# A change to a kernel

A Trainium2 kernel in Tile. Each change is traced through the code before it is run; then its result is given, and at the end why.

## The inputs

From the reference program:

~~~python
D_MODEL = 1024
BATCH = 1
SEQ = 256
DEPTH = 2
DIFF_QK_DIM = 64
DIFF_V_DIM = 2 * DIFF_QK_DIM
N_DIFF_HEADS = (D_MODEL // 2) // DIFF_V_DIM
DIFF_WIDTH = N_DIFF_HEADS * DIFF_V_DIM
SG_GROUP_DIM = 128
N_SG_GROUPS = (D_MODEL // 2) // SG_GROUP_DIM
SG_WIDTH = N_SG_GROUPS * SG_GROUP_DIM
MIX_WIDTH = DIFF_WIDTH + SG_WIDTH
CHUNK = 128
QK_COLS = N_DIFF_HEADS * 2 * DIFF_QK_DIM
IN_COLS = 2 * QK_COLS + DIFF_WIDTH + 2 * SG_WIDTH
ROPE_THETA = 10000.0
Q_BLOCK = 128
N_EXPERT_GROUPS = 4
EXPERTS_PER_GROUP = 8
N_EXPERTS = N_EXPERT_GROUPS * EXPERTS_PER_GROUP
TOP_K_IN_GROUP = 2
D_EXPERT = 512
DEEPNORM_ALPHA = (2.0 * DEPTH) ** 0.25
DEEPNORM_BETA = (8.0 * DEPTH) ** -0.25
LN_EPS = 1e-5
ADA_SCALE = 0.1
kernel_name = "hymba_diffattn_sgmlp_hmoe_deepnorm"
~~~

The reference program's inputs, by name, type and shape:

~~~text
x: float32 [1, 256, 1024]
c: float32 [1, 1024]
w_ada: float32 [2, 1024, 6144]
b_ada: float32 [2, 6144]
w_in: float32 [2, 1024, 2560]
lambda_q1: float32 [2, 64]
lambda_k1: float32 [2, 64]
lambda_q2: float32 [2, 64]
lambda_k2: float32 [2, 64]
subln_g: float32 [2, 128]
sg_ln_g: float32 [2, 4, 128]
sg_ln_b: float32 [2, 4, 128]
w_spatial: float32 [2, 4, 128, 128]
b_spatial: float32 [2, 4, 128]
w_out: float32 [2, 1024, 1024]
ln1_g: float32 [2, 1024]
ln1_b: float32 [2, 1024]
w_group: float32 [2, 1024, 4]
b_group: float32 [2, 4]
w_router: float32 [2, 4, 1024, 8]
b_router: float32 [2, 4, 8]
w_gate: float32 [2, 32, 1024, 512]
w_up: float32 [2, 32, 1024, 512]
w_down: float32 [2, 32, 512, 1024]
ln2_g: float32 [2, 1024]
ln2_b: float32 [2, 1024]
~~~

## The kernel

This version passes the check below. Parts that the changes do not touch are left out, as marked.

~~~python
import math
from contextlib import ExitStack
import concourse.bass as bass
import concourse.tile as tile
from concourse import mybir
from concourse._compat import with_exitstack
F32 = mybir.dt.float32
BF16 = mybir.dt.bfloat16
I32 = mybir.dt.int32
AF = mybir.ActivationFunctionType
ALU = mybir.AluOpType
AX = mybir.AxisListType
PSUM = bass.MemoryType.PSUM
P = 128
SLOTS = 64
RING = 18
FIXED = 4
WIDE = 8
EPS = 1e-5
LNEXP = "natural_log_exp_and_others"
OFF = 1024.0
@with_exitstack
def kernel_body(
    ctx: ExitStack,
    tc: tile.TileContext,
    x, c, w_ada, b_ada, w_in, lambda_q1, lambda_k1, lambda_q2, lambda_k2, subln_g,
    sg_ln_g, sg_ln_b, w_spatial, b_spatial, w_out, ln1_g, ln1_b, w_group, b_group,
    w_router, b_router, w_gate, w_up, w_down, ln2_g, ln2_b, rope_cos, rope_sin,
    out,
):
    nc = tc.nc
    V, S, G, T = nc.vector, nc.scalar, nc.gpsimd, nc.tensor
    L = w_in.shape[0]
    D = x.shape[2]
    NT = x.shape[1]
    NTC = NT // P
    KD = D // P
    DE = w_gate.shape[3]
    KF = DE // P
    NE = w_gate.shape[1]
    NG = w_group.shape[2]
    EG = NE // NG
    NR = NE - FIXED
    UNITS = [[(p0 + j, 64 * j, 64) for j in range(2)] for p0 in range(0, FIXED + WIDE, 2)]
    FOURS = [[(p0 + j, 32 * j, 32) for j in range(4)] for p0 in range(FIXED + WIDE, NE, 4)]
    UNITS += FOURS[:-2] + [FOURS[-1], FOURS[-2]]
    NU = len(UNITS)
    NQ = (NU + 1) // 2
    H = 4
    ALPHA = (2.0 * L) ** 0.25
    HALF = D // 2
    ctx.enter_context(tc.manual_schedule())
    ring = ctx.enter_context(tc.tile_pool(name="ring", bufs=1))
    const = ctx.enter_context(tc.tile_pool(name="const", bufs=1))
    small_pool = ctx.enter_context(tc.tile_pool(name="small", bufs=1))
    TWO = ("mx", "smx", "sgst", "bnst", "mv", "rs", "nm", "attss", "attrs", "adaraw",
           "rs_vln", "rs_yln", "rs_tln", "rs_vat", "rs_yat", "rs_tat")
    class small:
        @staticmethod
        def tile(shape, dt, tag, name):
            return small_pool.tile(shape, dt, tag=tag, name=name, bufs=2 if tag in TWO else 1)
    rows = ctx.enter_context(tc.tile_pool(name="rows", bufs=1))
    pa = ctx.enter_context(tc.tile_pool(name="pa", bufs=2, space=PSUM))
    py = ctx.enter_context(tc.tile_pool(name="py", bufs=4, space=PSUM))
    pm = ctx.enter_context(tc.tile_pool(name="pm", bufs=2, space=PSUM))
    stream = []
    def add(key, src):
        stream.append((key, src))
    def add_k(keys_srcs, halves=(0, 1)):
        for hf in halves:
            for key, w in keys_srcs:
                add(key + (hf,), w.rearrange("(p k) f -> p k f", k=KD)[:, 4 * hf:4 * hf + 4, :])
    ADA_COLS = {"s1": (0, 2048), "g1": (2048, 3072), "s2": (3072, 5120), "g2": (5120, 6144)}
    def add_ada(l, part, ks):
        c0, c1 = ADA_COLS[part]
        n = 2048 // (c1 - c0)
        for k in ks:
            add(("ada", l, part, k), w_ada[l].rearrange("(p k) f -> p k f", k=KD)[:, n * k:n * k + n, c0:c1])
    def add_in(l, secs):
        for s in secs:
            add_k([(("in", l, s), w_in[l][:, s * 512:(s + 1) * 512])])
    def add_out(l):
        for hf in (1, 0):
            for h in range(2):
                src = (w_out[l][hf * 512:(hf + 1) * 512, h * 512:(h + 1) * 512]
                       .rearrange("(k p) f -> p k f", p=P))
                add(("out", l, h, hf), src)
    def down_parts(i):
        if i == NU - 1:
            return [((0, 4), (0, 512)), ((0, 2), (512, 1024)), ((2, 4), (512, 1024))]
        return [((0, 2), (0, 1024)), ((2, 4), (0, 1024))]
    def add_experts(l):
        def of(w, place, k, ks, cs_=None):
            def src(e):
                v = w[l][bass.ds(e, 1)].rearrange("o (p k) f -> p (o k) f", k=k) if place >= FIXED else (
                    w[l, place].rearrange("(p k) f -> p k f", k=k))
                v = v[:, ks[0]:ks[1], :]
                return v if cs_ is None else v[:, :, cs_[0]:cs_[1]]
            return src
# ... lines 100 to 107 left out
    Q_, K_, V_, U_, VS_ = 0, 1, 2, 3, 4
# ... lines 109 to 128 left out
    slots = [ring.tile([P, 4 * 512], F32, tag=f"w{i}", name=f"w{i}") for i in range(RING)]
    free = list(range(RING))
    held, slot_of, taken = {}, {}, {}
    keys = {}
    pos = {"issued": 0, "done": 0}
    later = []
    def pump(limit=RING):
        while pos["issued"] < len(stream) and pos["issued"] - pos["done"] < limit:
            key, src = stream[pos["issued"]]
            slot_of[key] = free.pop(0)
            cond = {}
            if key[0] in ("gate", "up", "down"):
                l, place = key[1], key[2]
                if place >= FIXED and (l, place) not in taken:
                    taken[l, place] = [
                        nc.values_load(keys[l][0:1, i, place - FIXED:place - FIXED + 1],
                                       engines=[mybir.EngineType.SP], min_val=0, max_val=m)
                        for i, m in ((0, NE * NT + NE - 1), (1, NE - 1))]
                if place >= FIXED:
                    cond = {"cond": taken[l, place][0] > NE - 1}
# ... lines 149 to 156 left out
    def done(*keys):
        for key in keys:
            held.pop(key)
            free.append(slot_of.pop(key))
            pos["done"] += 1
        pump()
    class Work:
        def __init__(self, name, sizes):
            self.stack, self.sizes, self.name = ExitStack(), sizes, name
            self.pool = self.stack.enter_context(tc.tile_pool(name=name, bufs=1))
        def tile(self, shape, dt, tag, name, bufs=None):
            return self.pool.tile(shape, dt, tag=tag, name=f"{name}_{self.name}", bufs=bufs or self.sizes.get(tag, 1))
    def front_pool(l):
        return Work(f"front{l}", {"t2": 3, "aT": 2})
    def moe_pool(l):
        return Work(f"moe{l}", {"XT": 3})
    cT = const.tile([P, KD], F32, name="cT")
    nc.sync.dma_start(cT, c.rearrange("o (p k) -> (o p) k", k=KD))
    X = const.tile([P, NTC, KD, P], F32, name="X")
    fp = front_pool(0)
    xin = fp.tile([P, NTC, D], F32, tag="hT", name="xin")
    def Xn(tci, half=None):
        v = X[:, tci] if half is None else X[:, tci, :, half * 64:(half + 1) * 64]
        return v.rearrange("t k p -> t p k")
    badac = const.tile([P, L, 6, KD], F32, name="badac")
    cos = const.tile([P, NTC, 32], F32, name="cos")
    sin = const.tile([P, NTC, 32], F32, name="sin")
# ... lines 184 to 187 left out
    ident = const.tile([P, P], F32, name="ident")
# ... lines 189 to 191 left out
    identb = const.tile([P, P], BF16, name="identb")
    V.tensor_copy(identb, ident)
    maskb = const.tile([P, P], BF16, name="maskb")
# ... lines 195 to 197 left out
    onesb = const.tile([P, P], BF16, name="onesb")
    G.memset(onesb, 1.0)
    upper = const.tile([P, P], BF16, name="upper")
# ... lines 201 to 203 left out
    iota = const.tile([P, SLOTS], F32, name="iota")
    G.iota(iota, pattern=[[1, SLOTS]], base=-int(OFF), channel_multiplier=0,
           allow_small_or_imprecise_dtypes=True)
    desc = const.tile([P, 8], F32, name="desc")
    G.iota(desc, pattern=[[-1, 8]], base=8, channel_multiplier=0, allow_small_or_imprecise_dtypes=True)
    onec = const.tile([P, 1], F32, name="onec")
    G.memset(onec, 1.0)
    def dma(dst, src):
        later.append((dst, src))
    lncol = const.tile([P, 4, L, KD], F32, name="lncol")
    assert L == 2
    R_LN1G, R_LN1B, R_LN2G, R_LN2B, R_ADA, R_SG, R_BS, R_RT, NROW = 0, 2, 4, 6, 8, 12, 14, 15, 16
    rw3 = const.tile([P, D], BF16, name="rw3")
    pick3 = const.tile([P, 32], BF16, name="pick3")
    pick = fp.tile([P, 32], F32, tag="wT", name="pick")
    V.tensor_tensor(pick, ident[:, 0:32], ident[:, 64:96], op=ALU.add)
    V.tensor_tensor(pick3, pick, ident[:, 96:128], op=ALU.add)
    rws = const.tile([NROW, 1], F32, name="rws")
# ... lines 222 to 227 left out
    fold = const.tile([P, NG + NE], F32, name="fold")
    V.tensor_tensor(fold, ident[:, 0:NG + NE], ident[:, 64:64 + NG + NE], op=ALU.add)
    sublnc = const.tile([P, L], F32, name="sublnc")
    selg = const.tile([P, 2], F32, name="selg")
    for i in range(2):
        V.tensor_tensor(selg[:, i:i + 1], ident[:, 64 * i:64 * i + 1], ident[:, 64 * i + 32:64 * i + 33], op=ALU.add)
    wrs = [const.tile([P, KD, NG + NE], F32, name=f"wr{l}") for l in range(L)]
    lam = const.tile([P, L], F32, name="lam")
    stage = {}
    def lam_init(l):
        return 0.8 - 0.6 * math.exp(-0.3 * l)
    def load_spatial(l, fp):
        wsp = fp.tile([P, 4, P], F32, tag="wT", name=f"wsp{l}")
        if l == 0:
            dma(wsp, w_spatial[l].rearrange("g t s -> t g s"))
        else:
            G.dma_start(wsp, w_spatial[l].rearrange("g t s -> t g s"))
        stage["w", l] = wsp
    def spatial_T(l, fp):
        wsp = stage.pop(("w", l))
        G.affine_select(wsp, wsp, pattern=[[0, 4], [-1, P]], base=0, channel_multiplier=1,
                        compare_op=ALU.is_ge, fill=0.0)
        ps = pm.tile([P, 4, P], F32, tag="m", name=f"wTps{l}")
        for g in range(4):
            T.transpose(ps[:, g, :], wsp[:, g, :], ident)
        S.copy(wsp, ps)
        return wsp
    def setup_loads(fp):
        dma(cos, rope_cos.rearrange("(c p) f -> p c f", p=P))
        dma(sin, rope_sin.rearrange("(c p) f -> p c f", p=P))
        rw = fp.tile([NROW, D], F32, tag="zu", name="rw")
# ... lines 259 to 272 left out
        gst = fp.tile([1, 2, 2, L * 64], F32, tag="gr", name="lamst")
# ... lines 274 to 281 left out
        def reorder(l, rg, rr):
            G.tensor_copy(wrs[l][:, :, 0:NG], rg)
            G.tensor_copy(wrs[l][:, :, NG:].rearrange("p k (g e) -> p g k e", g=NG), rr)
        for l in range(L):
            st = fp.tile([P, 3 * P], F32, tag="aT", name=f"rst{l}")
# ... lines 287 to 292 left out
    def setup_compute():
        lst = stage.pop("lam")
        sm = const.tile([1, 2, L], F32, name="lamsm")
# ... lines 296 to 298 left out
        ex = const.tile([1, 2, L], F32, name="lamex")
        S.activation(ex, sm, AF.Exp)
        lr = const.tile([1, L], F32, name="lamrow")
# ... lines 302 to 305 left out
    def setup_lambda():
        lr = stage.pop("lr")
        ps = pm.tile([P, 512], F32, tag="m", name="lamps")
        T.matmul(ps[:, 0:L], onec[0:1, :].to_broadcast([1, P]), lr, start=True, stop=True)
        V.tensor_copy(lam, ps[:, 0:L])
    def scale_rows(fp):
        rw = stage["rw"]
        V.tensor_scalar_mul(rw, rw, rws)
        four = fp.tile([NROW, 4, 32], F32, tag="aT", name="four")
        V.tensor_copy(four, ident[0:NROW, 0:32].unsqueeze(1).to_broadcast([NROW, 4, 32]))
        stage["four"] = four
    def split_rows(fp):
        rw, four = stage.pop("rw"), stage.pop("four")
        for c0 in (0, 512):
            sl = slice(c0, c0 + 512)
            ps = pm.tile([P, 512], F32, tag="m", name="rwps")
# ... lines 322 to 324 left out
            r1 = fp.tile([P, 512], F32, tag="t2", name="rwr")
# ... lines 326 to 329 left out
    def spread(ps, r, c0, n, start, stop):
        T.matmul(ps, pick3[:, r:r + 1].to_broadcast([P, ps.shape[0]]), rw3[:, c0:c0 + n], start=start, stop=stop)
    csl = const.tile([P, KD], F32, name="csl")
    S.activation(csl, cT, AF.Silu)
    def cs(k):
        return csl[:, k:k + 1].to_broadcast([P, 32])
    S.preload_act_table_set(LNEXP)
    modc = const.tile([P, L, 4, KD], F32, name="modc")
    def ada_add(l, first, raw):
        src = 0 if first == 0 else 3
        V.tensor_tensor(modc[:, l, first:first + 2, :], raw, badac[:, l, src:src + 2, :], op=ALU.add)
    def ada_sum(l, part, folded, meanwhile=None):
        ps = pa.tile([P, 512], F32, tag="a", name=f"ada{l}_{part}")
# ... lines 343 to 355 left out
    def ada_cols(l, first, ps, pool):
        r = pool.tile([P, 512], F32, tag="t2", name=f"adar{l}_{first}")
        S.copy(r, ps)
        raw = small.tile([P, 2, KD], F32, tag="adaraw", name=f"adaraw{l}_{first}")
        for k0 in (0, 4):
            tp = pm.tile([64, 4, 2, 2, 32], F32, tag="m", name="adaT")
            for k in range(4):
                T.transpose(tp[:, k].rearrange("p w h c -> p (w h c)"), r[:, k0 + k::KD], ident)
            for h in range(2):
                V.tensor_copy(raw[64 * h:64 * h + 64, :, k0:k0 + 4].rearrange("p w k -> p k w"),
                              tp[:, :, :, h, 0])
        ada_add(l, first, raw)
# ... lines 368 to 393 left out
    def gate_sum(l, part, which, ps=None):
        if ps is None:
            ps = pa.tile([P, 512], F32, tag="a", name=f"gate{l}_{part}")
# ... lines 397 to 410 left out
    def gate_copy(l, which, ps, pool, tag="t2"):
        r = pool.tile([P, 512], F32, tag=tag, name=f"gr{l}_{which}")
        S.copy(r, ps)
        return r
    def gate_finish(full, r):
        for h in range(2):
            ps2 = pm.tile([P, 512], F32, tag="m", name="gtps")
            T.matmul(ps2, selg[:, h:h + 1].to_broadcast([P, P]), r, start=True, stop=True)
            S.activation(full[:, h * 512:(h + 1) * 512], ps2, AF.Identity, bias=onec)
    def rescale_step(h, r, op):
        ps = pm.tile([P, 512], F32, tag="m", name="rsps")
        spread(ps, r, h * 512, 512, True, True)
        for tci in range(NTC):
            V.tensor_tensor(Xn(tci, h), Xn(tci, h), ps.rearrange("t (p k) -> t p k", k=KD), op=op)
    def rescale(rg, rb):
        for h in range(2):
            rescale_step(h, rg, ALU.mult)
            rescale_step(h, rb, ALU.add)
    def affine_cols(l, sub):
        gc = small.tile([P, KD], F32, tag=f"gc{sub}", name=f"gc{l}_{sub}")
        bc = small.tile([P, KD], F32, tag=f"bc{sub}", name=f"bc{l}_{sub}")
        sh, sc = modc[:, l, 2 * sub, :], modc[:, l, 2 * sub + 1, :]
        V.tensor_scalar_add(gc, sc, 1.0)
        if sub == 0 and l == 0:
            V.tensor_copy(bc, sh)
            return gc, bc
        g, b = (lncol[:, 0, l], lncol[:, 1, l]) if sub else (lncol[:, 2, l - 1], lncol[:, 3, l - 1])
        V.tensor_tensor(bc, b, gc, op=ALU.mult)
        V.tensor_tensor(bc, bc, sh, op=ALU.add)
        V.tensor_tensor(gc, gc, g, op=ALU.mult)
        return gc, bc
    def rstd_of(dst, v, scale, shape, nm, meanwhile=None):
        ve = small.tile(shape, F32, tag="rs_v" + nm, name="rsv")
        V.tensor_scalar(ve, v, scale, EPS, op0=ALU.mult, op1=ALU.add)
        y = small.tile(shape, F32, tag="rs_y" + nm, name="rsy")
# ... lines 446 to 449 left out
        t = small.tile(shape, F32, tag="rs_t" + nm, name="rst")
# ... lines 451 to 460 left out
    def mean_rstd(st):
        mv = small.tile([P, 2], F32, tag="mv", name="mv")
        V.bn_aggr(mv, st)
        rs = small.tile([P, 1], F32, tag="rs", name="rs")
        rstd_of(rs, mv[:, 1:2], 1.0, [P, 1], "ln")
        return mv[:, 0:1], rs
    def normalise(tci):
        st = small.tile([P, 2, 6], F32, tag="bnst", name="bnst")
        flat = X[:, tci].rearrange("t k p -> t (k p)")
        for h in range(2):
            V.bn_stats(st[:, h, :], flat[:, h * 512:(h + 1) * 512])
        mu, rs = mean_rstd(st)
        V.tensor_scalar(flat, flat, mu, rs, op0=ALU.subtract, op1=ALU.mult)
    def normalise_psum(tci, ps, st):
        mu, rs = mean_rstd(st)
        nm = small.tile([P, 1], F32, tag="nm", name="nm")
        V.scalar_tensor_tensor(nm, mu, -1.0, rs, op0=ALU.mult, op1=ALU.mult)
        S.activation(Xn(tci, 1), ps[1].rearrange("t (p k) -> t p k", k=KD), AF.Identity, scale=rs, bias=nm)
        V.tensor_scalar(Xn(tci, 0), ps[0].rearrange("t (p k) -> t p k", k=KD), mu, rs,
                        op0=ALU.subtract, op1=ALU.mult)
    def transpose_X(pool, tag, tci, kk):
        ps = pool.tile([P, 4, P], F32, tag=tag, name="hTps")
        for k in range(4):
            T.transpose(ps[:, k, :], X[:, tci, kk + k, :], ident)
        return ps
    def make_hT(dst_k, gc, bc, tci, early=None):
        for kk in range(0, KD, 4):
            ps = early.pop((tci, kk)) if early else transpose_X(pm, "m", tci, kk)
            for i in range(4):
                k = kk + i
                dst = dst_k(k)[:, tci * P:(tci + 1) * P]
                if kk == 0:
                    V.tensor_scalar(dst, ps[:, i, :], gc[:, k:k + 1], bc[:, k:k + 1], op0=ALU.mult, op1=ALU.add)
                else:
                    S.activation(dst, ps[:, i, :], AF.Identity, scale=gc[:, k:k + 1], bias=bc[:, k:k + 1])
    def mixing(l, fp, y_prev, sts):
        hT = fp.tile([P, KD, NT], F32, tag="hT", name="hT")
        def section(l, s, tci):
            ps = pa.tile([P, 512], F32, tag="a", name=f"sec{l}_{s}_{tci}")
            for k in range(KD):
                T.matmul(ps, hT[:, k, tci * P:(tci + 1) * P], held["in", l, s, k // 4][:, k % 4, :],
                         start=(k == 0), stop=(k == KD - 1))
                if tci == NTC - 1 and k % 4 == 3:
                    done(("in", l, s, k // 4))
            return ps
        gc, bc = affine.pop(l) if l else affine_cols(l, 0)
        if l > 0:
            gsum1 = gate_sum(l, "g1", 2)
            normalise_psum(0, y_prev[0], sts[0])
        for tci in range(NTC):
            make_hT(lambda k: hT[:, k], gc, bc, tci, early)
            if tci == 0:
                if l > 0:
# ... lines 514 to 521 left out
        qk = fp.tile([P, 2, H, NT], F32, tag="qk", name="qk")
        rq = {}
        def rope(ps, which, tci):
            pv = ps.rearrange("t (m h f) -> t m h f", h=2, f=32)
            a = fp.tile([P, 8, 2, 32], F32, tag="t2", name="ropea")
            b = fp.tile([P, 8, 2, 32], F32, tag="t2", name="ropeb")
# ... lines 528 to 536 left out
        def qk_T(which, tci):
            a = rq.pop((which, tci))
            ps = pm.tile([P, H, P], F32, tag="m", name="qkTps")
            for h in range(H):
                T.transpose(ps[:, h, :], a[:, h * P:(h + 1) * P], ident)
            S.copy(qk[:, which, :, tci * P:(tci + 1) * P], ps)
        zv = fp.tile([P, NTC, 512], F32, tag="zv", name="zv")
        def vs_part(tci):
            ps = section(l, VS_, tci)
            S.activation(zv[:, tci, :], ps, AF.Gelu)
        def vs_stats():
            mv = small.tile([P, NTC, 4, 2], F32, tag="sgmv", name="sgmv")
            for tci in range(NTC):
                for g in range(4):
                    st = small.tile([P, 6], F32, tag="sgst", name="sgst")
                    V.bn_stats(st, zv[:, tci, g * P:(g + 1) * P])
                    V.bn_aggr(mv[:, tci, g, :], st)
            rs = small.tile([P, NTC, 4], F32, tag="sgrs", name="sgrs")
            rstd_of(rs.rearrange("p c g -> p (c g)"), mv[:, :, :, 1].rearrange("p c g -> p (c g)"), 1.0,
                    [P, NTC * 4], "sg")
            return mv, rs
        def vs_norm(mv, rs):
            for tci in range(NTC):
                for g in range(4):
                    z = zv[:, tci, g * P:(g + 1) * P]
                    V.tensor_scalar(z, z, mv[:, tci, g, 0:1], rs[:, tci, g:g + 1], op0=ALU.subtract, op1=ALU.mult)
            for c0, op in ((0, ALU.mult), (512, ALU.add)):
                ps = pm.tile([P, 512], F32, tag="m", name="sgps")
                spread(ps, R_SG + l, c0, 512, True, True)
                for tci in range(NTC):
                    V.tensor_tensor(zv[:, tci, :], zv[:, tci, :], ps, op=op)
        kcols = [(0, P), (P, 3 * P)]
        es = {}
        def scores(h):
            s_ps = [py.tile([P, 512], F32, tag="s", name=f"s{h}_{m}") for m in range(2)]
# ... lines 572 to 579 left out
            mx = small.tile([P, 2, 2], F32, tag="mx", name="mx")
            e = fp.tile([P, 2, 3 * P], F32, tag="t2", name=f"e{h}")
            sm = small.tile([P, 2, 2], F32, tag="smx", name="smx")
# ... lines 583 to 601 left out
        def a_T(h):
            e = es.pop(h)
            ps = pm.tile([P, 3, P], F32, tag="m", name="aTps")
            for i in range(3):
                T.transpose(ps[:, i, :], e[:, 0, i * P:(i + 1) * P], ident)
            t = fp.tile([P, 3, P], F32, tag="aT", name=f"aT{h}")
            V.tensor_copy(t, ps)
            aTs[h] = t
        def att(h):
            vh = slice(h * P, (h + 1) * P)
            t = aTs.pop(h)
            T.matmul(ovs[0][:, h, :], t[:, 0, :], vv[:, 0, vh], start=True, stop=True)
            T.matmul(ovs[1][:, h, :], t[:, 1, :], vv[:, 0, vh], start=True, stop=False)
            T.matmul(ovs[1][:, h, :], t[:, 2, :], vv[:, 1, vh], start=False, stop=True)
        def att_norm(ov, qc):
            ss = small.tile([P, H], F32, tag="attss", name="attss")
            at = fp.tile([P, H, P], F32, tag="t2", name=f"at{qc}")
            for h in range(H):
                S.activation(at[:, h, :], ov[:, h, :], AF.Square, accum_out=ss[:, h:h + 1])
            rs = small.tile([P, H], F32, tag="attrs", name="attrs")
            rstd_of(rs, ss, 1.0 / P, [P, H], "at")
            V.tensor_tensor(at, ov, rs.unsqueeze(2).to_broadcast([P, H, P]), op=ALU.mult)
            return at
        def att_T(qc, at):
            ps = pm.tile([P, H, P], F32, tag="m", name="attT")
            for h in range(H):
                T.transpose(ps[:, h, :], at[:, h, :], ident)
            V.tensor_scalar(cat[:, :, qc * P:(qc + 1) * P], ps, sublnc[:, l:l + 1], 1.0 - lam_init(l),
                            op0=ALU.mult, op1=ALU.mult)
        def spatial(wT):
            for n in range(NTC):
                ps = py.tile([P, 512], F32, tag="s", name="mix")
                spread(ps, R_BS, l * 512, 512, True, True)
                for g in range(4):
                    T.matmul(ps[:, g * P:(g + 1) * P], zv[:, n, g * P:(g + 1) * P], wT[:, g, :],
                             start=False, stop=True, skip_group_check=True)
                zn = zu[:, :, n * P:(n + 1) * P]
                V.tensor_tensor(zn, zn, ps.rearrange("c (g t) -> c g t", g=4), op=ALU.mult)
        def u_part(g):
            ps = pa.tile([P, 512], F32, tag="a", name=f"u{g}")
            for k in range(KD):
                T.matmul(ps[:, 0:NT], held["in", l, U_, k // 4][:, k % 4, g * P:(g + 1) * P], hT[:, k, :],
                         start=(k == 0), stop=(k == KD - 1))
                if g == 3 and k % 4 == 3:
                    done(("in", l, U_, k // 4))
            S.activation(zu[:, g, :], ps[:, 0:NT], AF.Gelu)
        def rescale_part(i):
            if l == 0:
                return
            h, (r, op) = i // 2, ((R_LN2G, ALU.mult), (R_LN2B, ALU.add))[i % 2]
            ps = pm.tile([P, 512], F32, tag="m", name="rsps")
            spread(ps, r + l - 1, h * 512, 512, True, True)
            row = fp.tile([P, 512], F32, tag="t2", name="rsrow")
            S.copy(row, ps)
            for tci in range(NTC):
                G.tensor_tensor(Xn(tci, h), Xn(tci, h), row.rearrange("t (p k) -> t p k", k=KD), op=op)
        folds = ada_fold(l, "s2")
        def fold_on(n):
            for _ in range(n):
                next(folds, None)
# ... lines 662 to 682 left out
        zu = fp.tile([P, 4, NT], F32, tag="zu", name="zu")
        folds_too = ada_fold_too(l + 1, "s1") if l + 1 < L else iter(())
        def fold_too(n):
            for _ in range(n):
                next(folds_too, None)
# ... lines 688 to 709 left out
        vv = fp.tile([P, NTC, 512], F32, tag="zv", name="vv")
# ... lines 711 to 718 left out
        ovs = [py.tile([P, 512], F32, tag="s", name=f"att{qc}").rearrange("t (h d) -> t h d", h=H) for qc in range(NTC)]
        cg = fp.tile([P, 2, D], F32, tag="hT", name="cg")
# ... lines 721 to 733 left out
        def wo(tci, h, hf):
            w = held["out", l, h, hf]
            if hf == 1:
                o_ps[tci].append(py.tile([P, 512], F32, tag="s", name=f"wo{tci}{h}"))
            for kk in range(4):
                T.matmul(o_ps[tci][h], (cat, zu)[hf][:, kk, tci * P:(tci + 1) * P], w[:, kk, :],
                         start=(hf == 1 and kk == 0), stop=(hf == 0 and kk == 3))
            if tci == NTC - 1:
                done(("out", l, h, hf))
# ... lines 743 to 760 left out
    def residual(tci, h, ps, gt, pool):
        t = pool.tile([P, 512], F32, tag="t2", name="res")
        V.tensor_tensor(t, ps, gt[:, h * 512:(h + 1) * 512], op=ALU.mult)
        xv = Xn(tci, h)
        V.tensor_tensor(xv, xv, t.rearrange("t (p k) -> t p k", k=KD), op=ALU.add)
    def one_hot_max(lg, shape, nm, res):
        red = shape[:-1] + [1]
        n = shape[-1]
        m = small.tile(red, F32, tag="ohm" + nm, name="ohm" + nm)
        oh = small.tile(shape, F32, tag="oh" + nm, name="oh" + nm)
        f = small.tile(red, F32, tag="ohf" + nm, name="ohf" + nm)
# ... lines 772 to 780 left out
    def routing(l, wr, asum, fp):
        Xp = fp.tile([P, KD, 3 * NTC * P // 2], F32, tag="Xp", name="Xp")
        parts = Xp.bitcast(BF16).rearrange("t k (a c d) -> t a c k d", a=3, c=NTC)
        rem = []
        lgT = fp.tile([P, NT], F32, tag="sg", name="lgT")
# ... lines 786 to 788 left out
        ada_cols(l, 2, ada_sum(l, "s2", KD // 2), fp)
        gc, bc = affine_cols(l, 1)
        S.copy(parts[:, 0, 0], X[:, 0])
        rem.append(fp.tile([P, KD, P], F32, tag="eo", name="rem0"))
        G.tensor_tensor(rem[0], X[:, 0], parts[:, 0, 0], op=ALU.subtract)
        S.copy(parts[:, 0, 1], X[:, 1])
        rem.append(fp.tile([P, KD, P], F32, tag="XT", name="rem1"))
        G.tensor_tensor(rem[1], X[:, 1], parts[:, 0, 1], op=ALU.subtract)
        hTs = [fp.tile([P, KD // 2, NT], F32, tag="XT", name=f"hT{i}") for i in range(2)]
        def hk(k):
            return hTs[k // 4][:, k % 4]
        make_hT(hk, gc, bc, 0, early)
        S.copy(parts[:, 1, 0], rem[0])
        G.tensor_tensor(parts[:, 2, 0], rem[0], parts[:, 1, 0], op=ALU.subtract)
        for kk in (0, 4):
            early[1, kk] = transpose_X(py, "s", 1, kk)
        make_hT(hk, gc, bc, 1, early)
        S.copy(parts[:, 1, 1], rem[1])
        G.tensor_tensor(parts[:, 2, 1], rem[1], parts[:, 1, 1], op=ALU.subtract)
        rem.clear()
        NL = NG + NE
        ps = pa.tile([P, 512], F32, tag="a", name="rt")
        for k in range(0, KD, 2):
            for j in range(2):
                T.matmul(ps[64 * j:64 * j + NL, 0:NT], wr[:, k + j, :], hk(k + j),
                         start=(k == 0), stop=(k == KD - 2))
        V.tensor_copy(lgT[0:NL], ps[0:NL, 0:NT])
        S.copy(lgT[64:64 + NL], ps[64:64 + NL, 0:NT])
        ps2 = pa.tile([P, 512], F32, tag="a", name="rt2")
        lgp = ps2[:, 0:NTC * NL].rearrange("p (c n) -> p c n", c=NTC)
# ... lines 819 to 821 left out
        lgbig = fp.tile([P, NTC, NL + 2 * NE], F32, tag="wt", name="lgbig")
# ... lines 823 to 831 left out
        ge = small.tile(sh3, F32, tag="ge", name="ge")
        def experts_of_groups():
            yield from one_hot_max(le, sh4, "a", ra)
            yield V.scalar_tensor_tensor(le2, ra[1], -3.0e38, le, op0=ALU.mult, op1=ALU.add)
            yield from one_hot_max(le2, sh4, "b", rb)
            yield V.tensor_tensor(both, ra[1], rb[1], op=ALU.add)
        def group():
            yield from one_hot_max(gl, sh3, "g", rg)
            yield V.tensor_tensor(ge, gl, rg[0].to_broadcast(sh3), op=ALU.subtract)
# ... lines 841 to 844 left out
        S.activation(ge, ge, AF.Exp)
        mk = small.tile(sh4, BF16, tag="mk", name="mk")
        V.tensor_tensor(mk, both, goh.unsqueeze(3).to_broadcast(sh4), op=ALU.mult)
        mkf = mk.rearrange("p c g e -> p c (g e)")
        ps3 = pa.tile([P, 512], F32, tag="a", name="rt3")
        pos_ps = ps3[:, 0:NTC * NE].rearrange("p (c e) -> p c e", e=NE)
        T.matmul(pos_ps[:, 0, :], upper, mkf[:, 0, :], start=True, stop=True)
        T.matmul(pos_ps[:, 1, :], upper, mkf[:, 1, :], start=True, stop=False)
        T.matmul(pos_ps[:, 1, :], onesb, mkf[:, 0, :], start=False, stop=True)
        cnt_ps = ps3[:, NTC * NE:NTC * NE + NE]
        T.matmul(cnt_ps, onesb, mkf[:, 0, :], start=True, stop=False)
        T.matmul(cnt_ps, onesb, mkf[:, 1, :], start=False, stop=True)
        posm = small.tile([P, NTC, NE], F32, tag="posm", name="posm")
        V.scalar_tensor_tensor(posm, mkf, -OFF, pos_ps, op0=ALU.mult, op1=ALU.add)
        def rest(pool):
            dv = small.tile([P, NTC, NG], F32, tag="dv", name="dv")
            V.tensor_tensor(dv, rb[0].rearrange("p c g o -> p c (g o)"), ra[0].rearrange("p c g o -> p c (g o)"),
                            op=ALU.subtract)
            S.activation(dv, dv, AF.Exp)
            gp = small.tile([P, NTC, 1], F32, tag="gp", name="gp")
            V.tensor_reduce(gp, ge, axis=AX.X, op=ALU.add)
            V.reciprocal(gp, gp)
            V.tensor_tensor(goh, goh, gp.to_broadcast(sh3), op=ALU.mult)
            w1 = small.tile(sh3, F32, tag="w1", name="w1")
            V.tensor_scalar_add(w1, dv, 1.0)
            V.reciprocal(w1, w1)
            V.tensor_tensor(w1, w1, goh, op=ALU.mult)
            V.tensor_tensor(dv, w1, dv, op=ALU.mult)
            comb = small.tile(sh4, F32, tag="comb", name="comb")
            V.tensor_tensor(comb, ra[1], w1.unsqueeze(3).to_broadcast(sh4), op=ALU.mult)
            V.tensor_tensor(rb[1], rb[1], dv.unsqueeze(3).to_broadcast(sh4), op=ALU.mult)
            V.tensor_tensor(comb, comb, rb[1], op=ALU.add)
            combf = comb.rearrange("p c g e -> p c (g e)")
            pc = pool.tile([P, NTC + 4, NE], F32, tag="wt", name="pc")
            V.tensor_copy(pc[:, 0:NTC + 1, :].rearrange("p c e -> p (c e)"), ps3[:, 0:(NTC + 1) * NE])
            return combf, pc
        def places(comb, pc, pool, done_):
            key, rank, more = (pc[:, NTC + 1 + i, :] for i in range(3))
            sh = [P, NR, NR]
            yield V.scalar_tensor_tensor(key, pc[:, NTC, :], float(NE), iota[:, 0:NE], op0=ALU.mult, op1=ALU.add)
            one = pool.tile(sh, BF16, tag="eo", name="one")
            kr, rr = key[:, FIXED:], rank[:, FIXED:]
            yield V.tensor_tensor(one, kr.unsqueeze(1).to_broadcast(sh), kr.unsqueeze(2).to_broadcast(sh), op=ALU.is_gt)
            yield V.tensor_reduce(rr, one, axis=AX.X, op=ALU.add)
            V.memset(more[:, 0:FIXED], 32.0)
            V.tensor_scalar(more[:, FIXED:], rr, float(WIDE), 32.0, op0=ALU.is_lt, op1=ALU.mult)
            V.tensor_scalar_add(rr, rr, -OFF)
            yield V.tensor_tensor(one, rr.unsqueeze(1).to_broadcast(sh),
                                  iota[:, 0:NR].unsqueeze(2).to_broadcast(sh), op=ALU.is_equal)
            prod = pool.tile(sh, F32, tag="XT", name="prod")
            kt = small.tile([1, 2, NR], I32, tag="cn", name="cn")
            for i, (src, dst) in enumerate(((kr, key), (iota[:, FIXED:NE], rank))):
                V.tensor_tensor(prod[0:1], one[0:1], src[0:1].unsqueeze(1).to_broadcast([1, NR, NR]), op=ALU.mult)
                V.tensor_reduce(dst[0:1, FIXED:], prod[0:1], axis=AX.X, op=ALU.add)
                yield V.tensor_scalar_add(kt[:, i, :], dst[0:1, FIXED:], OFF)
            keys[l] = kt
            V.tensor_tensor(pc[:, 0:NTC + 1, :], pc[:, 0:NTC + 1, :],
                            more.unsqueeze(1).to_broadcast([P, NTC + 1, NE]), op=ALU.subtract)
            ovc = small.tile([P, NTC, NE], F32, tag="ovc", name="ovc")
            V.scalar_tensor_tensor(ovc, pc[:, 0:NTC, :], 32.0, comb, op0=ALU.is_ge, op1=ALU.mult)
            cm = small.tile([P, 1], F32, tag="cm", name="cm")
            V.tensor_reduce(cm, pc[:, NTC, :], axis=AX.X, op=ALU.max)
            V.tensor_scalar_add(cm, cm, 32.0)
            ci = small.tile([P, 1], I32, tag="ci", name="ci")
            yield V.tensor_copy(ci, cm)
            done_["over"] = ovc, ci
            for nm, src in (("pos", posm), ("comb", comb)):
                for tci in range(NTC):
                    yield V.tensor_tensor(prod, one, src[:, tci, FIXED:].unsqueeze(1).to_broadcast(sh), op=ALU.mult)
                    yield V.tensor_reduce(src[:, tci, FIXED:], prod, axis=AX.X, op=ALU.add)
                done_[nm] = True
        hTs.clear()
        return gc, bc, Xp, posm, rest, places, gsum
    def spill(l, gc, bc, Xp, ovc, ci, gt, mp):
        n = nc.values_load(ci[0:1, 0:1], min_val=0, max_val=NT + 32)
        with tc.If(n > SLOTS):
            parts = Xp.bitcast(BF16).rearrange("t k (a c d) -> t a c k d", a=3, c=NTC)
            for k in range(KD):
                ps = pa.tile([P, 512], F32, tag="a", name="ovh")
                for tci in range(NTC):
                    for a in range(3):
                        T.matmul(ps[:, tci * P:(tci + 1) * P], parts[:, a, tci, k, :], identb,
                                 start=(a == 0), stop=(a == 2))
                S.activation(Xp[:, k, 0:NT], ps[:, 0:NT], AF.Identity, scale=gc[:, k:k + 1], bias=bc[:, k:k + 1])
            with tc.For_i(0, NE, 1) as e:
                for kk in range(KF):
                    f0 = kk * P
                    wg = mp.tile([P, KD, P], F32, tag="XT", name="ovg", bufs=3)
                    G.dma_start(wg, w_gate[l][bass.ds(e, 1), :, f0:f0 + P].rearrange(
                        "o (p k) f -> p (o k) f", k=KD))
                    wu = mp.tile([P, KD, P], F32, tag="XT", name="ovu", bufs=3)
                    G.dma_start(wu, w_up[l][bass.ds(e, 1), :, f0:f0 + P].rearrange(
                        "o (p k) f -> p (o k) f", k=KD))
                    wd = [mp.tile([P, 512], F32, tag=tag, name=f"ovd_{tag}", bufs=1) for tag in ("a", "aT")]
                    for h in range(2):
                        G.dma_start(wd[h], w_down[l][bass.ds(e, 1), f0:f0 + P, h * 512:(h + 1) * 512].rearrange(
                            "o p f -> p (o f)"))
                    gps = pa.tile([P, 512], F32, tag="a", name="ovgp")
                    ups = pa.tile([P, 512], F32, tag="a", name="ovup")
                    for ps, w in ((gps, wg), (ups, wu)):
                        for k in range(KD):
                            T.matmul(ps[:, 0:NT], w[:, k, :], Xp[:, k, 0:NT], start=(k == 0), stop=(k == KD - 1))
                    aT = mp.tile([P, NT], F32, tag="sg", name="ova", bufs=1)
                    S.activation(aT, gps[:, 0:NT], AF.Silu)
                    V.tensor_tensor(aT, aT, ups[:, 0:NT], op=ALU.mult)
                    for tci in range(NTC):
                        for h in range(2):
                            ps = pm.tile([P, 512], F32, tag="m", name="ovps")
                            T.matmul(ps, aT[:, tci * P:(tci + 1) * P], wd[h], start=True, stop=True)
                            t = mp.tile([P, 512], F32, tag="t2", name="ovt")
                            V.tensor_scalar_mul(t, ps, ovc[:, tci, bass.ds(e, 1)])
                            V.tensor_tensor(t, t, gt[:, h * 512:(h + 1) * 512], op=ALU.mult)
                            xv = Xn(tci, h)
                            V.tensor_tensor(xv, xv, t.rearrange("t (p k) -> t p k", k=KD), op=ALU.add)
    def last_rows(l, mp):
        fg = mp.tile([P, D], F32, tag="XT", name="fing", bufs=3)
        fb = mp.tile([P, D], F32, tag="Xp", name="finb")
        for row, r in ((fg, R_LN2G + l), (fb, R_LN2B + l)):
            for h in range(2):
                ps = pm.tile([P, 512], F32, tag="m", name="finps")
                spread(ps, r, h * 512, 512, True, True)
                (V.tensor_copy if h else S.copy)(row[:, h * 512:(h + 1) * 512], ps)
        return fg, fb
    def experts(l, gc, bc, Xp, posm, rest, places, gsum, mp):
        Gs, Ws, XTs = {}, {}, {}
        parts = Xp.bitcast(BF16).rearrange("t k (a c d) -> t a c k d", a=3, c=NTC)
        def selection(q):
            g = mp.tile([P, NTC, 2 * P], BF16, tag="G", name=f"G{q}")
            for u, unit in enumerate(UNITS[2 * q:2 * q + 2]):
                (p0, _, w), n = unit[0], len(unit)
                sh = [P, NTC, n, w]
                V.tensor_tensor(g[:, :, u * P:(u + 1) * P].rearrange("p c (e s) -> p c e s", s=w),
                                iota[:, 0:w].unsqueeze(1).unsqueeze(1).to_broadcast(sh),
                                posm[:, :, p0:p0 + n].unsqueeze(3).to_broadcast(sh), op=ALU.is_equal)
            Gs[q] = g
        def weights(q):
            t = mp.tile([P, NTC, 2 * P], F32, tag="W", name=f"W{q}")
            for u, unit in enumerate(UNITS[2 * q:2 * q + 2]):
                (p0, _, w), n = unit[0], len(unit)
                sh = [P, NTC, n, w]
                cols = slice(u * P, (u + 1) * P)
                V.tensor_tensor(t[:, :, cols].rearrange("p c (e s) -> p c e s", s=w),
                                Gs[q][:, :, cols].rearrange("p c (e s) -> p c e s", s=w),
                                comb[:, :, p0:p0 + n].unsqueeze(3).to_broadcast(sh), op=ALU.mult)
            Ws[q] = t
        def gather(q, js=(0, 1)):
            g = Gs[q]
            nj = len(js)
            for j in js:
                XTs[2 * q + j] = mp.tile([P, KD, P], F32, tag="XT", name=f"XT{2 * q + j}", bufs=3)
            for kk in range(0, KD, 2):
                ps = pm.tile([P, 2, 2, P], F32, tag="m", name="gps")[:, :, 0:nj, :]
                for k in (kk, kk + 1):
                    for a in range(3):
                        for tci in range(NTC):
                            T.matmul(ps[:, k - kk].rearrange("p j s -> p (j s)"), parts[:, a, tci, k, :],
                                     g[:, tci, js[0] * P:(js[-1] + 1) * P], start=(a == 0 and tci == 0), stop=(a == 2 and tci == NTC - 1))
                for k in (kk, kk + 1):
                    for i, j in enumerate(js):
                        dst = XTs[2 * q + j][:, k, :]
                        if kk % 4 == 0:
                            V.tensor_scalar(dst, ps[:, k - kk, i, :], gc[:, k:k + 1], bc[:, k:k + 1],
                                            op0=ALU.mult, op1=ALU.add)
                        else:
                            S.activation(dst, ps[:, k - kk, i, :], AF.Identity,
                                         scale=gc[:, k:k + 1], bias=bc[:, k:k + 1])
        y = [[py.tile([P, 512], F32, tag="s", name=f"y{tci}{h}") for h in range(2)] for tci in range(NTC)]
        wts, eos, fin = {}, {}, None
        st = small.tile([P, NTC, 2, 6], F32, tag="bnst2", name="bnst2")
        def proj(i, nm):
            xt = XTs[i]
            ps = pa.tile([P, 512], F32, tag="a", name=f"{nm}{i}")
            for k in range(KD):
                for place, c0, w in UNITS[i]:
                    T.matmul(ps[c0:c0 + w], xt[:, k, c0:c0 + w],
                             held[nm, l, place, k // 4][:, k % 4, :], start=(k == 0), stop=(k == KD - 1))
                if k % 4 == 3:
                    done(*[(nm, l, place, k // 4) for place, _, _ in UNITS[i]])
            return ps
        def scatter(i, tci, hs=(0, 1)):
            wt, eo = wts[i], eos[i]
            for h in hs:
                T.matmul(y[tci][h], wt[:, tci, :], eo[:, h, :],
                         start=(i == 0), stop=(i == NU - 1))
        def add_x():
            for tci in range(NTC):
                for h in range(2):
                    T.matmul(y[tci][h], ident, Xn(tci, h), start=False, stop=False)
        def w_T(i):
            w = Ws[i // 2]
            ps = pm.tile([P, NTC, P], F32, tag="m", name="wtps")
            for tci in range(NTC):
                T.transpose(ps[:, tci, :], w[:, tci, (i % 2) * P:(i % 2 + 1) * P], ident)
            t = mp.tile([P, NTC, P], F32, tag="wt", name=f"wt{i}", bufs=1)
            S.copy(t, ps)
            wts[i] = t
        gr = gate_copy(l, 5, gsum, mp)
        selection(0)
        gather(0, (0,))
        comb, pc = rest(mp)
        gt2 = rows.tile([P, D], F32, tag="row", name=f"gt{l}")
        weights(0)
        placed = {}
        sort = places(comb, pc, mp, placed)
        def sort_on(until):
            while until not in placed and next(sort, None) is not None:
                pass
        sort_on("over")
        for i in range(NU):
            gps = proj(i, "gate")
            sg = mp.tile([P, 512], F32, tag="sg", name=f"sg{i}", bufs=1)
            S.activation(sg, gps, AF.Silu)
            if i % 2 == 1 and i // 2 + 1 < NQ:
                gather(i // 2 + 1, range(len(UNITS[i + 1:i + 3])))
            last = i == NU - 1
            if last:
                scatter(i - 1, 0)
                scatter(i - 1, 1)
            ups = proj(i, "up")
            XTs.pop(i)
            a = mp.tile([P, 512], F32, tag="a", name=f"act{i}", bufs=1)
            V.tensor_tensor(a, sg, ups, op=ALU.mult)
            if i == 0:
                gate_finish(gt2, gr)
                gather(0, (1,))
            if i % 2 == 0 and i // 2 + 1 < NQ:
                if i == 0:
                    sort_on("pos")
                selection(i // 2 + 1)
            if 0 < i and not last:
                scatter(i - 1, 0)
            ps = pm.tile([P, KF, P], F32, tag="m", name="atps")
            for kk in range(KF):
                T.transpose(ps[:, kk, :], a[:, kk::KF], ident)
            aT = mp.tile([P, KF, P], F32, tag="aT", name=f"eaT{i}", bufs=1)
            V.tensor_copy(aT, ps)
            if i > 0:
                if not last:
                    scatter(i - 1, 1)
                wts.pop(i - 1)
                eos.pop(i - 1)
            w_T(i)
            if i % 2 == 1 and i // 2 + 1 < NQ:
                weights(i // 2 + 1)
            if i == 0:
                sort_on("comb")
            eo = mp.tile([P, 2, 512], F32, tag="eo", name=f"eo{i}", bufs=1)
            eos[i] = eo
            dps = [pm.tile([P, 512], F32, tag="m", name="dps") for h in range(2)]
            for part in down_parts(i):
                ks, cs_ = part
                for kk in range(*ks):
                    for h in range(cs_[0] // 512, cs_[1] // 512):
                        c0 = h * 512 - cs_[0]
                        for place, s0, w in UNITS[i]:
                            T.matmul(dps[h][s0:s0 + w], aT[:, kk, s0:s0 + w],
                                     held["down", l, place, part][:, kk - ks[0], c0:c0 + 512],
                                     start=(kk == 0), stop=(kk == KF - 1))
                done(*[("down", l, place, part) for place, _, _ in UNITS[i]])
                for h in range(cs_[0] // 512, cs_[1] // 512):
                    if ks[1] == KF:
                        V.tensor_tensor(eo[:, h, :], dps[h], gt2[:, h * 512:(h + 1) * 512], op=ALU.mult)
                if last and part == ((0, 2), (512, 1024)):
                    for tci in range(NTC):
                        scatter(i, tci, (0,))
                    for tci in range(NTC):
                        V.bn_stats(st[:, tci, 0, :], y[tci][0])
            if i == NU - 3:
                rescale(R_LN1G + l, R_LN1B + l)
            if i == NU - 2:
                add_x()
                if l + 1 == L:
                    fin = last_rows(l, mp)
                if l + 1 < L:
                    affine[l + 1] = affine_cols(l + 1, 0)
        S.preload_act_table_set(LNEXP)
        for tci in range(NTC):
            scatter(NU - 1, tci, (1,))
            V.bn_stats(st[:, tci, 1, :], y[tci][1])
        sts = [st[:, tci] for tci in range(NTC)]
        return y, sts, fin
    y, sts = None, None
    early, affine = {}, {}
    for l in range(L):
        if l == 0:
            copies = setup_loads(fp)
            pump()
            for f in copies:
                f()
            def x_in():
                for tci in range(NTC):
                    (V.tensor_copy if tci else S.copy)(X[:, tci], xin[:, tci].rearrange("t (p k) -> t k p", k=KD))
            def first_X(k):
                if k == 3:
                    x_in()
                elif k == 5:
                    for tci in range(NTC):
                        for kk in (0, 4):
                            early[tci, kk] = transpose_X(py, "s", tci, kk)
            ada_cols(0, 0, ada_sum(0, "s1", 0, first_X), fp)
            del xin
        else:
            fp = front_pool(l)
            load_spatial(l, fp)
        asum = mixing(l, fp, y, sts)
        fp.stack.close()
        mp = moe_pool(l)
        gc, bc, Xp, posm, rest, places, gsum = routing(l, wrs[l], asum, mp)
        y, sts, fin = experts(l, gc, bc, Xp, posm, rest, places, gsum, mp)
        if l + 1 == L:
            fg, fb = fin
            mv = small.tile([P, NTC, 2], F32, tag="fmv", name="fmv")
            for tci in range(NTC):
                V.bn_aggr(mv[:, tci, :], sts[tci])
            rs = small.tile([P, NTC], F32, tag="frs", name="frs")
            os = [mp.tile([P, D], F32, tag="XT", name=f"o{tci}", bufs=3) for tci in range(NTC)]
            pieces = [(tci, h, slice(h * 512, (h + 1) * 512)) for tci in range(NTC) for h in range(2)]
            def centre():
                for tci, h, cs in pieces:
                    yield V.scalar_tensor_tensor(os[tci][:, cs], y[tci][h], mv[:, tci, 0:1], fg[:, cs],
                                                 op0=ALU.subtract, op1=ALU.mult)
            centred = centre()
            rstd_of(rs, mv[:, :, 1], 1.0, [P, NTC], "fin", centred)
            for _ in centred:
                pass
            for tci, h, cs in pieces:
                o = os[tci][:, cs]
                V.scalar_tensor_tensor(o, o, rs[:, tci:tci + 1], fb[:, cs], op0=ALU.mult, op1=ALU.add)
                (nc.sync if h else S).dma_start(out[0, tci * P:(tci + 1) * P, cs], o)
        mp.stack.close()
_INS = ['x', 'c', 'w_ada', 'b_ada', 'w_in', 'lambda_q1', 'lambda_k1', 'lambda_q2', 'lambda_k2', 'subln_g',
        'sg_ln_g', 'sg_ln_b', 'w_spatial', 'b_spatial', 'w_out', 'ln1_g', 'ln1_b', 'w_group', 'b_group',
        'w_router', 'b_router', 'w_gate', 'w_up', 'w_down', 'ln2_g', 'ln2_b']
_OUTS = [((1, 256, 1024), 'float32')]
def _rope_tables(seq, dim):
    import numpy as _np
    inv = 1.0 / (_np.float32(10000.0) ** (_np.arange(0, dim, 2, dtype=_np.float32) / _np.float32(dim)))
    ang = _np.arange(seq, dtype=_np.float32)[:, None] * inv[None, :].astype(_np.float32)
    return _np.cos(ang).astype(_np.float32), _np.sin(ang).astype(_np.float32)
def kernel(**inputs):
    import numpy as _np
    import concourse.bacc as _bacc
    import concourse.tile as _tile
    from concourse import mybir as _mybir
    from concourse.bass_utils import run_bass_kernel_spmd as _run
    nc = _bacc.Bacc("TRN2", target_bir_lowering=False, num_devices=1)
    arrays, args = {}, []
    def take(name, a):
        arrays[f"in_{name}_dram"] = a
        args.append(nc.dram_tensor(f"in_{name}_dram", a.shape, _mybir.dt.from_np(a.dtype),
                                   kind="ExternalInput").ap())
# ... lines 1196 to 1200 left out
    for i, (shape, dtype) in enumerate(_OUTS):
        args.append(nc.dram_tensor(f"out_{i}_dram", shape, _mybir.dt.from_np(_np.dtype(dtype)),
# ... lines 1203 to 1208 left out
~~~

## The check

Each version is built for the chip and then run in the instruction-level simulator with its race detector on. The run must end, and the outputs must be finite and agree with the reference within bounds. A version can fail by a data race, a semaphore race, a deadlock, NaN or inf, wrong values, a read of memory that it has not written, or a refusal by the build. The simulator fills memory that was never written with NaN and refuses most reads of bytes that still belong to an earlier tile. Tile gives a tile its slot at its first write; tiles of one tag take their slots in the order in which the code first writes them, while other ready work may be reordered; a deadlock over slots is found when the kernel is built.

## Change 1, to the kernel above

~~~diff
--- before.py
+++ after.py
@@ -917,10 +917,16 @@
         return gc, bc, Xp, posm, rest, places, gsum
     def spill(l, gc, bc, Xp, ovc, ci, gt, mp):
         n = nc.values_load(ci[0:1, 0:1], min_val=0, max_val=NT + 32)
+        wg = Xp[:, :, NT:NT + P]
+        wu = mp.tile([P, KD, P], F32, tag="XT", name="ovu", bufs=3)
+        wd = [mp.tile([P, 512], F32, tag=tag, name=f"ovd_{tag}", bufs=1) for tag in ("a", "aT")]
+        aT = mp.tile([P, NT], F32, tag="sg", name="ova", bufs=1)
+        t = mp.tile([P, 512], F32, tag="t2", name="ovt")
+        gps, ups = [pa.tile([P, 512], F32, tag="a", name=f"ovp{i}") for i in range(2)]
+        ps = pm.tile([P, 512], F32, tag="m", name="ovps")
         with tc.If(n > SLOTS):
             parts = Xp.bitcast(BF16).rearrange("t k (a c d) -> t a c k d", a=3, c=NTC)
             for k in range(KD):
-                ps = pa.tile([P, 512], F32, tag="a", name="ovh")
                 for tci in range(NTC):
                     for a in range(3):
                         T.matmul(ps[:, tci * P:(tci + 1) * P], parts[:, a, tci, k, :], identb,
@@ -929,29 +935,21 @@
             with tc.For_i(0, NE, 1) as e:
                 for kk in range(KF):
                     f0 = kk * P
-                    wg = mp.tile([P, KD, P], F32, tag="XT", name="ovg", bufs=3)
                     G.dma_start(wg, w_gate[l][bass.ds(e, 1), :, f0:f0 + P].rearrange(
                         "o (p k) f -> p (o k) f", k=KD))
-                    wu = mp.tile([P, KD, P], F32, tag="XT", name="ovu", bufs=3)
                     G.dma_start(wu, w_up[l][bass.ds(e, 1), :, f0:f0 + P].rearrange(
                         "o (p k) f -> p (o k) f", k=KD))
-                    wd = [mp.tile([P, 512], F32, tag=tag, name=f"ovd_{tag}", bufs=1) for tag in ("a", "aT")]
                     for h in range(2):
                         G.dma_start(wd[h], w_down[l][bass.ds(e, 1), f0:f0 + P, h * 512:(h + 1) * 512].rearrange(
                             "o p f -> p (o f)"))
-                    gps = pa.tile([P, 512], F32, tag="a", name="ovgp")
-                    ups = pa.tile([P, 512], F32, tag="a", name="ovup")
-                    for ps, w in ((gps, wg), (ups, wu)):
+                    for pp, w in ((gps, wg), (ups, wu)):
                         for k in range(KD):
-                            T.matmul(ps[:, 0:NT], w[:, k, :], Xp[:, k, 0:NT], start=(k == 0), stop=(k == KD - 1))
-                    aT = mp.tile([P, NT], F32, tag="sg", name="ova", bufs=1)
+                            T.matmul(pp[:, 0:NT], w[:, k, :], Xp[:, k, 0:NT], start=(k == 0), stop=(k == KD - 1))
                     S.activation(aT, gps[:, 0:NT], AF.Silu)
                     V.tensor_tensor(aT, aT, ups[:, 0:NT], op=ALU.mult)
                     for tci in range(NTC):
                         for h in range(2):
-                            ps = pm.tile([P, 512], F32, tag="m", name="ovps")
                             T.matmul(ps, aT[:, tci * P:(tci + 1) * P], wd[h], start=True, stop=True)
-                            t = mp.tile([P, 512], F32, tag="t2", name="ovt")
                             V.tensor_scalar_mul(t, ps, ovc[:, tci, bass.ds(e, 1)])
                             V.tensor_tensor(t, t, gt[:, h * 512:(h + 1) * 512], op=ALU.mult)
                             xv = Xn(tci, h)
@@ -1112,6 +1110,7 @@
             if i == NU - 3:
                 rescale(R_LN1G + l, R_LN1B + l)
             if i == NU - 2:
+                spill(l, gc, bc, Xp, *placed["over"], gt2, mp)
                 add_x()
                 if l + 1 == L:
                     fin = last_rows(l, mp)
~~~

### Trace

**Step 1. Hunks in order.**
- Hunk 1: tiles of `spill` are made before `tc.If`: `wu` (tag XT), `wd` (tags a, aT), `aT` (tag sg), `t` (tag t2), `gps`/`ups` (PSUM pa, tag a), `ps` (PSUM pm, tag m). `wg` becomes the view `Xp[:, :, NT:NT + P]`. The `ovh` tile goes; its matmuls now use the pm tile.
- Hunk 2: per-iteration tiles go; the loop variable is renamed `pp`, so `ps` keeps naming the pm tile.
- Hunk 3: `spill(...)` is called at `i == NU - 2`, before `add_x()`. No printed line called it earlier.

**Step 2. When the call happens.** FIXED + WIDE is 12, so there are 6 two-expert units; places 12..31 give 5 four-expert units. NU = 11, NQ = 6, and the call ends trip i = 9. Gathers run at i = 1, 3, 5, 7, 9 for q = 1..5, and the last is `gather(5, (0,))`, which writes XT10. Does overwriting `Xp` destroy input still needed? The i = 9 gather sits in the middle of that trip, and trip 10 fails `i // 2 + 1 < NQ` and is even. Nothing reads `parts` after the call, so `Xp` is free there.

**Step 3. Inside Xp.** The shape is [128, 8, 384] fp32. In bf16 each k has 768 elements, ordered a, c, d. At k = 0, six matmuls read row 0 of `parts`, then ScalarE writes `Xp[:, 0, 0:256]`; k = 1 reads its own row, and k = 7 likewise. Each row is overwritten only after its own matmuls, and the PSUM tile is the data path between them. `wg` covers columns 256..383, which held the tail of the bf16 parts. Its first DMA comes after the k loop in code, and `Xp` is one tracked tile, so that write waits on the matmul reads. Later matmuls read `Xp[:, k, 0:NT]`, disjoint from `wg`. `w[:, k, :]` is [128, 128] with unit inner step. Both halves are written before being read.

**Step 4. SBUF slots.** XT has three slots: XT10 is live, XT9 and XT8 have had their last reads in `proj`. `wu` takes one, then `fg` in `last_rows` takes another after its turn. Tag a: act9 was last read by the transposes into `atps`. Tag aT: eaT9 was last read by the down matmuls just above. Tag sg: sg9 was last read by the multiply that makes act9. Tag t2: `gr` was last read in `gate_finish` at i = 0. None of these holders needs an instruction coming after the spill, so no cycle over slots appears. `eo9` and `wt9`, still needed by `scatter(9, ...)`, use tags eo and wt, which spill does not touch. No tag grows: wd is 2 KiB, `aT` 1 KiB, `wu` 4 KiB.

**Step 5. PSUM.** pa has two slots, py four, pm two, each a bank: 8 in all. `gps` and `ups` fill pa once gate9 and up9 have been consumed. `ps` needs one pm slot; both `dps` tiles were consumed by the multiplies into `eo`. The four y banks stay open in py and are untouched. Can a start flag from spill clear y's bits? The Trainium skill's PSUM page confines the clearing to the output's own 2 KiB bank and quadrants, so y's partial sums survive. In `ps`, the tci = 0 group ends before the tci = 1 group starts, and clearing bits leaves the data.

**Step 6. Reuse in the loops.** For e = 0, kk = 0: DMAs into `wg`, `wu`, `wd`; 16 matmuls; Silu; multiply; then four rounds of `ps` and `t`. The second round's matmul overwrites `ps` that VectorE has just read, and `t` is overwritten after the add into X. At kk = 1 the DMA into `wg` follows matmuls that read it. Single buffering costs overlap only: these are the same-tile hazards whose waits Tile generates. From kk = 3 to e = 1 the default back edge is an all-engine barrier. The last trip e = 31 has the same form. `wg` no longer has its own slot, but the reads and writes remain recorded on `Xp`.

**Step 7. Values.** Does `ovc` match the order of e? `places` computes it with unsorted `comb` and `pc`, before yielding "over", and the in-place sort comes afterwards. e indexes `w_gate[l]` in original order. The threshold agrees: n = max(count - more) + 32 exceeds 64 exactly when a count passes 64 for wide or fixed places, or 32 for narrow ones. Those positions satisfy `pos - more >= 32`. `gc` and `bc` use the suffix 1; `affine_cols(l + 1, 0)` writes suffix 0. Rescaling of X occurred at i = 8, so spill adds onto finished X, and `add_x` follows.

**Step 8. First writers and engines.** `ci` and `ovc` are written by `sort_on("over")` before the loop, and their tags are written next only in the following layer. `gt2` is finished at i = 0. GpSimd only issues DMAs into SBUF; PSUM is read by ScalarE and VectorE. `t` is the fp32 SBUF output of `V.tensor_scalar_mul(t, ps, ...)` with a [P, 1] scalar. `values_load` bounds the value by 288, and 256 + 32 does not exceed that.

**Step 9. Untaken branch.** Could later code read a tile written only inside the If? `wu`, `wd`, `aT`, `t`, `gps`, `ups` and `ps` are local to spill and are not returned. `fb` of tag Xp is filled by its own two copies before use. X holds valid data either way. Ring DMAs issued earlier use another pool, and their waits concern matmuls already ahead of the branch. In `pump`, left-out lines issue those DMAs; their details stay open.

**Step 10. Weighing.** No race, unwritten read, slot cycle or wrong value follows from the printed lines. The riskiest access is the `wg` DMA into columns of `Xp` that held live parts; the finished i = 9 gather and the k loop preceding the DMA close it. What remains is how the builder treats tiles made outside the If and first written inside it under the manual schedule, with no printed line against it. The forecast is a pass.

Verdict before the run: it passes the check (chance of passing: 70 in 100).

### Result

The version passed the check. It also gave the right result on a Trainium2 chip.

## Why change 1 passed

A near version deadlocked:

~~~text
DeadlockException: Deadlock detected!
Tile ovg_moe0_3530 (needed by I-3453, BassTileConditionalBlock from kernel.py::920) is waiting for a slot of tag 'XT' of pool 'moe0' (bufs=3); only 1 of that tag's slots is held (by XT10_moe0_3212), but this control-flow block can't start until as many are free as its body uses.
If the tiles on a line above must be live at the same time, raise bufs= for their tag or give some of them another tag.
  line 1205, in kernel: with _tile.TileContext(nc) as tc:
~~~

From that version to this one (the hunks that bear on the fault; one other is left out):

~~~diff
--- before.py
+++ after.py
@@ -918,8 +918,14 @@
     def spill(l, gc, bc, Xp, ovc, ci, gt, mp):
         n = nc.values_load(ci[0:1, 0:1], min_val=0, max_val=NT + 32)
+        wg = Xp[:, :, NT:NT + P]
+        wu = mp.tile([P, KD, P], F32, tag="XT", name="ovu", bufs=3)
+        wd = [mp.tile([P, 512], F32, tag=tag, name=f"ovd_{tag}", bufs=1) for tag in ("a", "aT")]
+        aT = mp.tile([P, NT], F32, tag="sg", name="ova", bufs=1)
+        t = mp.tile([P, 512], F32, tag="t2", name="ovt")
+        gps, ups = [pa.tile([P, 512], F32, tag="a", name=f"ovp{i}") for i in range(2)]
+        ps = pm.tile([P, 512], F32, tag="m", name="ovps")
         with tc.If(n > SLOTS):
             parts = Xp.bitcast(BF16).rearrange("t k (a c d) -> t a c k d", a=3, c=NTC)
             for k in range(KD):
-                ps = pa.tile([P, 512], F32, tag="a", name="ovh")
                 for tci in range(NTC):
                     for a in range(3):
@@ -930,27 +936,19 @@
                 for kk in range(KF):
                     f0 = kk * P
-                    wg = mp.tile([P, KD, P], F32, tag="XT", name="ovg", bufs=3)
                     G.dma_start(wg, w_gate[l][bass.ds(e, 1), :, f0:f0 + P].rearrange(
                         "o (p k) f -> p (o k) f", k=KD))
-                    wu = mp.tile([P, KD, P], F32, tag="XT", name="ovu", bufs=3)
                     G.dma_start(wu, w_up[l][bass.ds(e, 1), :, f0:f0 + P].rearrange(
                         "o (p k) f -> p (o k) f", k=KD))
-                    wd = [mp.tile([P, 512], F32, tag=tag, name=f"ovd_{tag}", bufs=1) for tag in ("ova1", "ova2")]
                     for h in range(2):
                         G.dma_start(wd[h], w_down[l][bass.ds(e, 1), f0:f0 + P, h * 512:(h + 1) * 512].rearrange(
                             "o p f -> p (o f)"))
-                    gps = pa.tile([P, 512], F32, tag="a", name="ovgp")
-                    ups = pa.tile([P, 512], F32, tag="a", name="ovup")
-                    for ps, w in ((gps, wg), (ups, wu)):
+                    for pp, w in ((gps, wg), (ups, wu)):
                         for k in range(KD):
-                            T.matmul(ps[:, 0:NT], w[:, k, :], Xp[:, k, 0:NT], start=(k == 0), stop=(k == KD - 1))
-                    aT = mp.tile([P, NT], F32, tag="sg", name="ova", bufs=1)
+                            T.matmul(pp[:, 0:NT], w[:, k, :], Xp[:, k, 0:NT], start=(k == 0), stop=(k == KD - 1))
                     S.activation(aT, gps[:, 0:NT], AF.Silu)
                     V.tensor_tensor(aT, aT, ups[:, 0:NT], op=ALU.mult)
                     for tci in range(NTC):
                         for h in range(2):
-                            ps = pm.tile([P, 512], F32, tag="m", name="ovps")
                             T.matmul(ps, aT[:, tci * P:(tci + 1) * P], wd[h], start=True, stop=True)
-                            t = mp.tile([P, 512], F32, tag="t2", name="ovt")
                             V.tensor_scalar_mul(t, ps, ovc[:, tci, bass.ds(e, 1)])
                             V.tensor_tensor(t, t, gt[:, h * 512:(h + 1) * 512], op=ALU.mult)
~~~

The delicate place is tag `XT` of pool `moe0`, which has three slots. At `i == NU - 2` the tile XT10 has been filled by `gather(5, (0,))`, and `proj(10, ...)` reads it only in the last trip, after the conditional block. One slot is therefore held throughout the block.

The message states the rule: the block cannot start until as many slots are free as its body uses. In the near version the body allocates `ovg` and `ovu` under `XT` for each of four `kk` passes, eight tiles with `bufs=3`. With two slots free it still could not start, so its need was all three. XT10 is released only after the block: a cycle, which the build reported.

The change leaves one `XT` tile for the block: `wu` is made once before `with tc.If(n > SLOTS):`. `wg` becomes `Xp[:, :, NT:NT + P]`, which needs no slot. One is needed and two are free. The view is safe because the last gather precedes the call, each `parts` row is read before `S.activation(Xp[:, k, 0:NT], ...)` overwrites it, and Tile orders the `wg` DMA after those reads of the same tile.

Single buffers cost only overlap. Whether the overflow branch was taken when the passing version ran is not shown; the near version was refused by the build and never ran.

The trace in hindsight. Step 4 decided it: XT10 live, one slot for `wu`, no holder blocking it. It missed the near version's danger: a control-flow block claims its whole body's slots before it starts, so unrolled tiles count together. Its tally of one `XT` tile is nevertheless correct. Step 3 closed the reuse of `Xp`, and step 5 the open y banks. The result settles step 10's doubt about tiles made outside the If and first written inside: the build accepts them. Step 9 rested partly on left-out lines of `pump`. The overflow arithmetic of steps 6 and 7 stays not run unless the branch was taken, which nothing printed shows.

To carry over. When tiles sit inside a Tile If or loop body, count for each tag the slots the whole body uses against the tag's slots less the tiles that the body does not use and that are held for use after the block, such as XT10 here.
